# Second-half y operands copied from the transpose banks by ScalarE, with the t sums renumbered and the first splits reordered

A Trainium2 kernel in raw Bass, reviewed for correctness before it was run.

## The reference

~~~python
import jax, jax.numpy as jnp
from jax import lax
import numpy as np
D_MODEL = 2048
BATCH = 1
SEQ = 512
DEPTH = 2
N_EVEN = (DEPTH + 1) // 2
N_ODD = DEPTH // 2
W_A = D_MODEL // 2
W_B = D_MODEL // 2
HEAD_DIM = 64
CONV_A = 3
CONV_B = 31
W_C = D_MODEL
POOL_WINDOWS = (2, 4, 8, 16)
N_POOL_GROUPS = len(POOL_WINDOWS)
G_C = W_C // N_POOL_GROUPS
EVEN_IN = 4 * W_A + 3 * W_B
ODD_IN = 2 * W_C
EPS = 1e-6
kernel_name = "hybrid_shortconv_conformer_pool_sandwich"
def _rmsnorm(x, g):
    xf = x.astype(jnp.float32)
    r = lax.rsqrt(jnp.mean(xf * xf, axis=-1, keepdims=True) + EPS)
    return (xf * r).astype(x.dtype) * g
def _layernorm(x, g, b):
    xf = x.astype(jnp.float32)
    mu = jnp.mean(xf, axis=-1, keepdims=True)
    var = jnp.mean(jnp.square(xf - mu), axis=-1, keepdims=True)
    return ((xf - mu) * lax.rsqrt(var + EPS)).astype(x.dtype) * g + b
def _causal_dwconv(x, w):
    k, c = w.shape
    return lax.conv_general_dilated(
        x, w[:, None, :].astype(x.dtype), window_strides=(1,),
        padding=[(k - 1, 0)], dimension_numbers=("NWC", "WIO", "NWC"),
        feature_group_count=c)
def _causal_pool_means(v):
    s = v.shape[1]
    cs = jnp.cumsum(v.astype(jnp.float32), axis=1)
    pos = jnp.arange(1, s + 1, dtype=jnp.int32)
    outs = []
    for win, c in zip(POOL_WINDOWS, jnp.split(cs, N_POOL_GROUPS, axis=-1)):
        shifted = jnp.pad(c, ((0, 0), (win, 0), (0, 0)))[:, :s]
        cnt = jnp.minimum(pos, win).astype(jnp.float32)[None, :, None]
        outs.append((c - shifted) / cnt)
    return jnp.concatenate(outs, axis=-1).astype(v.dtype)
def _even_mixer(h, w_in, a_conv, b_conv, b_conv_bias, b_ln_g, b_ln_b, w_out):
    p = h @ w_in
    a_x, a_b, a_c, a_z, b_val, b_gate, b_z = jnp.split(p, 7, axis=-1)
    ya = a_b * _causal_dwconv(a_c * a_x, a_conv)
    yb = b_val * jax.nn.sigmoid(b_gate)
    yb = _causal_dwconv(yb, b_conv) + b_conv_bias
    yb = jax.nn.silu(_layernorm(yb, b_ln_g, b_ln_b))
    u = jnp.concatenate([ya * jax.nn.silu(a_z), yb * jax.nn.silu(b_z)], axis=-1)
    return u @ w_out
def _odd_mixer(h, w_in, c_w, c_b, c_scale, w_out):
    p = h @ w_in
    v, z = jnp.split(p, 2, axis=-1)
    pooled = _causal_pool_means(v) - v
    bsz, s, _ = v.shape
    g = pooled.reshape(bsz, s, N_POOL_GROUPS, G_C)
    g = jnp.einsum("bsgc,gcd->bsgd", g, c_w) + c_b
    y = g.reshape(bsz, s, W_C) * c_scale
    return (y * jax.nn.silu(z)) @ w_out
def setup_inputs(seed: int = 0) -> dict:
    key = jax.random.key(seed)
    ks = jax.random.split(key, 24)
    f32 = jnp.float32
    def nrm(k, shape, scale):
        return jax.random.normal(k, shape, f32) * scale
    def gain(k, shape):
        return 1.0 + 0.05 * jax.random.normal(k, shape, f32)
    return {
        "x": jax.random.normal(ks[0], (BATCH, SEQ, D_MODEL), f32),
        "e_norm_pre": gain(ks[1], (N_EVEN, D_MODEL)),
        "e_norm_post": gain(ks[2], (N_EVEN, D_MODEL)),
        "e_w_in": nrm(ks[3], (N_EVEN, D_MODEL, EVEN_IN), D_MODEL ** -0.5),
        "e_a_conv": nrm(ks[4], (N_EVEN, CONV_A, W_A), CONV_A ** -0.5),
        "e_b_conv": nrm(ks[5], (N_EVEN, CONV_B, W_B), CONV_B ** -0.5),
        "e_b_conv_bias": nrm(ks[6], (N_EVEN, W_B), 0.02),
        "e_b_ln_g": gain(ks[7], (N_EVEN, W_B)),
        "e_b_ln_b": nrm(ks[8], (N_EVEN, W_B), 0.02),
        "e_w_out": nrm(ks[9], (N_EVEN, W_A + W_B, D_MODEL), (W_A + W_B) ** -0.5),
        "o_norm_pre": gain(ks[10], (N_ODD, D_MODEL)),
        "o_norm_post": gain(ks[11], (N_ODD, D_MODEL)),
        "o_w_in": nrm(ks[12], (N_ODD, D_MODEL, ODD_IN), D_MODEL ** -0.5),
        "o_c_w": nrm(ks[13], (N_ODD, N_POOL_GROUPS, G_C, G_C), G_C ** -0.5),
        "o_c_b": nrm(ks[14], (N_ODD, N_POOL_GROUPS, G_C), 0.02),
        "o_c_scale": gain(ks[15], (N_ODD, W_C)),
        "o_w_out": nrm(ks[16], (N_ODD, W_C, D_MODEL), W_C ** -0.5),
    }
def reference(x, e_norm_pre, e_norm_post, e_w_in, e_a_conv, e_b_conv, e_b_conv_bias,
              e_b_ln_g, e_b_ln_b, e_w_out, o_norm_pre, o_norm_post, o_w_in, o_c_w,
              o_c_b, o_c_scale, o_w_out):
    for layer in range(DEPTH):
        i = layer // 2
        if layer % 2 == 0:
            h = _rmsnorm(x, e_norm_pre[i])
            y = _even_mixer(h, e_w_in[i], e_a_conv[i], e_b_conv[i], e_b_conv_bias[i],
                            e_b_ln_g[i], e_b_ln_b[i], e_w_out[i])
            x = x + _rmsnorm(y, e_norm_post[i])
        else:
            h = _rmsnorm(x, o_norm_pre[i])
            y = _odd_mixer(h, o_w_in[i], o_c_w[i], o_c_b[i], o_c_scale[i], o_w_out[i])
            x = x + _rmsnorm(y, o_norm_post[i])
    return x
_drawn_inputs = setup_inputs
def setup_inputs(seed=0):
    import zlib
    import numpy as np
    out = dict(_drawn_inputs(seed))
    spreads = {}
    factors = {'e_b_conv_bias': 3.101, 'e_b_ln_b': 6.75}
    for name, (base, spread) in spreads.items():
        noise = np.random.default_rng([zlib.crc32(name.encode()), seed]).standard_normal(out[name].shape)
        drawn = base * np.exp(spread * noise) if base else spread * noise
        out[name] = __import__('jax').numpy.asarray(drawn.astype(out[name].dtype))
    for name, factor in factors.items():
        out[name] = (out[name] * factor).astype(out[name].dtype)
    return out
~~~

## The kernel before

This version passed the check below.

Parts that the change does not touch are left out, as marked.

~~~python
import math
from contextlib import ExitStack
import numpy as np
import concourse.bass as bass
from concourse import mybir
F32 = mybir.dt.float32
F32R = mybir.dt.float32r
BF16 = mybir.dt.bfloat16
ALU = mybir.AluOpType
ACT = mybir.ActivationFunctionType
AX = mybir.AxisListType
P = 128
D = 2048
T = 512
TT = T // P
KT = D // P
QUARTER = KT // 4
HALF = T // 2
R_BANK = 3
W_A = D // 2
CB = W_A // P
CONV_A, CONV_B = 3, 31
WINDOWS = (2, 4, 8, 16)
NG = len(WINDOWS)
EPS = 1e-6
SLAB = 2048
SLOTS = 4
RAW = 2
LOOKAHEAD = SLOTS - 1
NBLK = D // T
PAD = 32
# ... lines 32 to 36 left out
AHEAD = 6
AHEAD_SLOT = (0, 1, 2, 3, 1, 2)
PAIRS = KT
RING = 4
# ... lines 41 to 44 left out
AT_AHEAD = AT_O1 * SLOTS
AT_MAP = AT_AHEAD + AHEAD
MAP_TURN = tuple(AT_AHEAD // RAW - 15 + n for n in (3, 3, 4, 4))
KH = KT // 2
NH = D // 2
QW = KH * HALF
STEPS = 7 * 2 * 2
SLOT_AT = ({"A": 2, "B": 1, "C": 3, "D": 0}, {"A": 0, "B": 1, "C": 2, "D": 3})
FORMS = ({"a11": (1, 1), "a12": (2, 2), "n1": (3, 3), "s2": (4, 4), "s4": (5, 5), "s3": (6, 6),
# ... lines 54 to 56 left out
A_SUMS = 4
A11, A21, A12, A22 = range(4)
C11, C12, C22, C21 = A11, A21, A12, A22
SPLIT_FROM = (("c0", "c1", "c2", "c3", "b0", "b1", "b2", "b3", "c0", "c1", "c2", "c3",
# ... lines 61 to 65 left out
ADDED_FROM = ({8: "b4", 9: "b0", 10: "b1", 11: "b2"},
              {8: "b4", 9: "b0", 10: "b1", 11: "b2", 12: "b3", 13: "b4", 16: "b0", 17: "b1",
               20: "b3", 21: "b4", 22: "b0", 23: "b1", 24: "b1", 25: "b2", 26: "b3", 27: "b4"})
LOADED_TURN = ({0: 1, 1: 1, 2: 1, 3: 1, 4: 1, 5: 1, 6: 1, 7: 1, 12: 2, 13: 2, 14: 3, 15: 3,
# ... lines 70 to 72 left out
FIRST_LOADS = {"c0": 4, "c1": 4, "c2": 2, "c3": 1, "b0": 3, "b1": 3, "b2": 5, "b3": 4, "b4": 2}
FIRST_ADDS = len(ADDED_FROM[0])
T2, T3, T4 = range(3)
SUMS = 3 * 4
SUM_SLOT = {4 * j + 3 + m: 3 * j + m for j in range(4) for m in range(3)}
HALF_SLAB = SLAB // 2
X11, S1, X22, S2, X12, S4, S3 = range(7)
SWAPPED_HOME = {(S4, 1): ("z2", 0), (S2, 1): ("z1", 0), (S1, 2): ("v1", 1), (X22, 0): ("v2", 1)}
PAIR_FORMS = [*((kind, p) for kind in (S1, S4, S2, S3) for p in range(2)),
              (S1, 2), (X22, 0), (X22, 1), (S2, 2), (S4, 2), (S3, 2),
              *((kind, p - 1 if kind == X22 else p)
                for p in range(3, AHEAD) for kind in (S1, X22, S2, S4, S3)),
              *((kind, p - 1 if kind == X22 else p)
                for p in range(AHEAD, PAIRS) for kind in (X11, S1, X22, S2, X12, S4, S3)),
              (X22, PAIRS - 1)]
AT_FORM = {form: n for n, form in enumerate(PAIR_FORMS)}
EARLY_FROM = 1
HALVES = ("v1", "v2", "z1", "z2", "s3")
T_SUMS = {"y11": 1, "y21": 2, "y12": 3, "t1": 4, "y22": 5, "t2": 6, "t3": 7, "t4": 8}
T_SPLIT = {"t1": 1, "t2": 2, "t3": 3, "t4": 4}
POOLED_TILE = {j: j if j in (12, 13, 15) else 4 + j % 2
               for j in range(KT)}
POOLED_KEPT = (12, 13, 15)
POOLED_STORES = [[j for j in range(KT) if j % 2 == n and j not in POOLED_KEPT]
                 for n in range(2)]
SILU_OUT = range(8, 14)
A_X, A_B, A_C, A_Z, B_VAL, B_GATE, B_Z = (n * W_A for n in range(7))
MID = 0
POST1 = 2 * TT
SETS = 3 * TT
NORM_ORDER = (0, 2, 1, *range(3, SETS))
VECTORS = (("conv_b", CB * CONV_B), ("conv_a", CB * CONV_A), ("bias_b", CB), ("ln_g", CB),
           ("ln_b", CB), ("c_b", KT), ("c_scale", KT), ("pre", KT))
AT_VEC = {name: sum(n for _, n in VECTORS[:i]) for i, (name, _) in enumerate(VECTORS)}
NVEC = sum(n for _, n in VECTORS)
def build(nc, x, x_t, vec, e_post, e_in, e_out, o_pre, o_post, o_in, o_cw, o_out, out):
    ctx = ExitStack()
    with ctx:
# ... lines 111 to 117 left out
        def sem(name):
            return ctx.enter_context(nc.semaphore(name))
# ... lines 120 to 153 left out
        t1_lo = sb("t1_lo", [P, SLAB], F32R, at=scratch_at + 12 * T * 4)
        kept = sb("kept", [P, 2, HALF], at=diagonals_at)
        sums = sb("sums", [P, 2, HALF], at=junk_at)
        second_p5 = sb("second_p5", [P, HALF])
        sig, a_c, csum, mean, vsum, sq, _, x_rstd2, ln_rstd, sz0, sz1, x_rstd = (
            scratch[:, n * T:(n + 1) * T] for n in range(12))
# ... lines 160 to 180 left out
        y_hi, y_lo = ({name: form[:, n * SLAB:(n + 1) * SLAB]
                       for n, name in enumerate(("y11", "y21", "y12", "y22"))}
                      for form in (form_hi, form_lo))
        t_hi = {"t1": t1_hi[:, :], "t2": w_hi[:, 0, :], "t4": w_hi[:, 3, :], "t3": y_hi["y12"]}
        t_lo = {"t1": t1_lo[:, :], "t2": w_lo[:, 0, :], "t4": w_lo[:, 3, :], "t3": y_lo["y12"]}
        glu, prod = shifted[:, 0, :], shifted[:, 1, :]
        v_row, sum_a, sum_b = (shifted[:, n, :] for n in range(3))
# ... lines 188 to 191 left out
        s3_buffer = [rows[:, n:n + 2, :].rearrange("p a c -> p (a c)") for n in (14, 12)]
        t_sum = {**{name: rows[:, n:n + 4, :].rearrange("p a c -> p (a c)")
                    for name, n in (("t1", 0), ("y12", 4), ("t3", 4), ("y22", 8))},
                 "y11": shared["b1"], "t2": shared["c2"], "y21": shared["c3"], "t4": shared["c3"]}
        bank = [ctx.enter_context(nc.psum_tensor(f"bank{b}", [P, T], F32)) for b in range(8)]
        x_mid = nc.dram_tensor("x_mid", [T, D], F32, kind="Internal").ap()
        e_sums = nc.dram_tensor("e_sums", [3, 4, P, SLAB], F32, kind="Internal").ap()
        pair_sums = nc.dram_tensor("pair_sums", [4, AHEAD, P, HALF_SLAB], F32,
                                   kind="Internal").ap()
        pooled_rows = nc.dram_tensor("pooled_rows", [KT, P, T], F32, kind="Internal").ap()
        silu_rows = nc.dram_tensor("silu_rows", [KT, P, T], F32, kind="Internal").ap()
# ... lines 203 to 219 left out
        resid_loaded = [sem(f"resid_loaded{t}") for t in range(TT)]
        mid_stored = sem("mid_stored")
        out_stored = sem("out_stored")
        consts_set = sem("consts_set")
        pool_done = sem("pool_done")
        raw_loaded = [sem(f"raw_loaded{s}") for s in range(RAW)]
        hi_ready = sem("hi_ready")
        lo_ready = sem("lo_ready")
        slab_done = sem("slab_done")
        h_used = sem("h_used")
        bank_free = [sem(f"bank_free{b}") for b in range(8)]
        transposed = sem("transposed")
        stat_ready = sem("stat_ready")
        mid_squared = sem("mid_squared")
        mean_squared = sem("mean_squared")
        rstd_ready = sem("rstd_ready")
        normed = sem("normed")
        h_hi_ready = sem("h_hi_ready")
        dve_done = sem("dve_done")
        seeded_b = sem("seeded_b")
        seeded_a = sem("seeded_a")
        conv_done = sem("conv_done")
        csum_ready = sem("csum_ready")
        vsum_ready = sem("vsum_ready")
        ln_rstd_ready = sem("ln_rstd_ready")
        diagonals_ready = sem("diagonals_ready")
        ln_scaled = sem("ln_scaled")
        ln_silu = sem("ln_silu")
        gated = sem("gated")
        x_mid_ready = sem("x_mid_ready")
        v_used = sem("v_used")
        pool_hi_ready = sem("pool_hi_ready")
        t_summed = sem("t_summed")
        t_hi_ready = sem("t_hi_ready")
        t_lo_ready = sem("t_lo_ready")
        early_loaded = {kind: sem(f"early_loaded{kind}") for kind in (X11, S1, X12, X22)}
        early_summed = sem("early_summed")
# ... lines 257 to 313 left out
        def done(n):
            return n + SLOTS
        def uses4(b, part, n=0):
            mid = E1A // 2 + (0 if b == 7 else 1)
            return {"stat": E1A // 2, "mid": mid, "map": mid + TT}[part] + n
        def first_bank(c):
            return 4 if c % 2 == 0 else 0
# ... lines 321 to 375 left out
        FIRST = (AT_E2 * SLOTS, AT_MAP + SLOTS)
# ... lines 377 to 382 left out
        def _(sp):
# ... lines 384 to 622 left out
            def load_map(g):
                load_free(g, o_cw[g].rearrange("(k p) n -> p k n", p=P))
            sp.wait_ge(normed, 2 * TT)
            sp.wait_ge(mid_stored, 2 * 16 * TT)
            load_form(S1, 0)
            load_form(S1, 1)
# ... lines 629 to 633 left out
            load_form(S2, 1)
            sp.wait_ge(t_lo_ready, T_SPLIT["t1"])
            sp.wait_ge(t_summed, T_SUMS["t2"])
            load_form(S1, 2)
            load_form(X22, 0)
            for f, (kind, p) in enumerate(PAIR_FORMS):
                if p == PAIRS - 1 and kind in (S2, X12, S4, S3, X22):
                    continue
                if f == 2:
                    sp.wait_ge(t_summed, T_SUMS["t3"])
                    load_form(X22, 1)
                    load_form(S1, 3)
# ... lines 646 to 709 left out
            piece(1, o_out, "c2", 0, 0, 1, 0)
            sp.wait_ge(bank_free[7], uses4(7, "map", 0) + 2)
            piece(1, o_out, "c3", 0, 0, 1, 1)
            sp.wait_ge(bank_free[3], AT_O1 + 3)
# ... lines 714 to 716 left out
            piece(1, o_out, "b3", 1, 0, 1, 1)
            sp.wait_ge(bank_free[7], uses4(7, "map", 1) + 2)
            piece(1, o_out, "b1", 1, 0, 0, 1)
            sums_loads(o_out)
# ... lines 721 to 746 left out
        def _(pool):
# ... lines 748 to 774 left out
            for c in range(CB):
# ... lines 776 to 778 left out
                pool.wait_ge(csum_ready, c + 1)
            pool.wait_ge(bank_free[4], uses4(4, "stat") + 2)
            pool.wait_ge(early_stored, 16 * 4 * AHEAD)
            for c in range(CB):
# ... lines 783 to 789 left out
                pool.wait_ge(vsum_ready, c + 1)
            pool.wait_ge(bank_free[5], uses4(5, "stat") + 2)
            nc.gpsimd.tensor_tensor(token_power[:, :], token_var[:, :],
                                    minus_half[:, 0:1].to_broadcast([P, TT]),
                                    ALU.pow).then_inc(ln_rstd_ready, 1)
            powers(MID, 2 * TT)
            pool.wait_ge(normed, 2 * TT)
            nc.gpsimd.memset(shifted[:, :, 0:PAD], 0.0).then_inc(pads_set, 1)
            pool.wait_ge(pads_set, 1)
# ... lines 799 to 833 left out
        def _(pe):
# ... lines 835 to 861 left out
            def transposes(t, row):
                for j in range(4):
                    pe.wait_ge(normed, 2 * t + j // 2 + 1)
                    pe.wait_ge(bank_free[4 + j], uses4(4 + j, "mid", t) + 1)
                    for i in range(4):
                        k = 4 * j + i
# ... lines 868 to 907 left out
            pe.wait_ge(csum_ready, CB)
            pe.wait_ge(bank_free[4], uses4(4, "stat") + 1)
            nc.tensor.matmul(bank[4][:, :], ones[:, :], csum, start=True, stop=True)\
                .then_inc(stat_ready, 1)
            with pe.Fori(E1A + 1, E1A + E1B - 1) as i:
                feature_major(i, operand)
            pe.wait_ge(vsum_ready, CB)
            pe.wait_ge(bank_free[5], uses4(5, "stat") + 1)
            for t in range(TT):
                last = nc.tensor.matmul(bank[5][:, t:t + 1], vsum[:, t * P:(t + 1) * P],
                                        ones[:, 0:1], start=True, stop=True)
            last.then_inc(stat_ready, 1)
            feature_major(E1A + E1B - 1, operand)
            pe.wait_ge(diagonals_ready, 2 * TT)
            pe.wait_ge(bank_free[6], uses4(6, "stat") + 1)
            nc.tensor.matmul(bank[6][:, :], ones[:, :], ln_diagonals,
                             start=True, stop=True)\
                .then_inc(stat_ready, 1)
# ... lines 926 to 930 left out
            def form(layer, slot, k, tt):
                first = SLOT_AT[layer][slot] * QW + k * HALF + tt * P
                return form_hi[:, first:first + P], form_lo[:, first:first + P]
            def four(layer, dst, slot, s, tt, fresh):
# ... lines 935 to 978 left out
                                pe.wait_ge(a_lo_ready, FORMS[layer]["a22"][0])
                            last = four(layer, y_bank(nb, tt), "A", s, tt, False)
                            if tt == 1:
                                last.then_inc(slab_done, 1)
                            elif p == 1:
                                last.then_inc(chain_done, 1)
                        between(tt, nb)
            def first_transposes(tt, nb):
                if tt == 0:
                    transposes(nb, x_resid[nb])
            def mid_split(h, k):
                if k % QUARTER == 0:
                    b = 4 + k // QUARTER
                    pe.wait_ge(bank_free[b], uses4(b, "mid", (h + 1) * TT // 2) + 1)
            def ahead_slab(q):
                pe.wait_ge(lo_ready, AT_AHEAD + q + 1)
                pe.wait_ge(bank_free[q],
                           AT_O1 + 1 if q < SLOTS else uses4(q, "mid", TT) + 1)
                for k in range(KT):
                    if (q, k) == (SLOTS - 1, KH):
                        transposes(3, x_resid[3])
                    if q == 0:
                        mid_split(0, k)
                    m = h_halves[0][:, 0, k, :], h_halves[1][:, 0, k, :]
                    last = product(pair_bank(q, 0 if k < KH else 2),
                                   weights(AHEAD_SLOT[q], k, P), m, k == 0, k % KH == KH - 1,
                                   True)
                last.then_inc(slab_done, 1)
            projection(0, AT_E2 + 1, lambda b: uses4(b, "mid") + 1, first_transposes)
            for q in range(AHEAD):
                ahead_slab(q)
                if q == 0:
                    transposes(2, x_resid[2])
            def half_product(kind, p, dst, m, fresh):
                f = AT_FORM[kind, p]
                pe.wait_ge(form_lo_ready, f + 1)
                hi, lo = ring(w_hi, f), ring(w_lo, f)
                for k in range(KH):
                    last = product(dst, (hi[:, k * P:(k + 1) * P], lo[:, k * P:(k + 1) * P]),
                                   (m[0][:, k * HALF:(k + 1) * HALF],
                                    m[1][:, k * HALF:(k + 1) * HALF]),
                                   fresh and k == 0, k == KH - 1, True)
                last.then_inc(form_done, 1)
            def y_part(name):
                return y_hi[name], y_lo[name]
            def t_part(name):
                pe.wait_ge(t_lo_ready, T_SPLIT[name])
                return t_hi[name], t_lo[name]
            def pair_bank_free(p, n, evicted):
                if (p, n) == (AHEAD + 1, 2):
                    pe.wait_ge(v12_ready, AHEAD - 1)
                elif p < AHEAD + 2:
                    early = n + (4 if p % 2 else 0)
                    pe.wait_ge(z21_silu, early + 1)
                    pe.wait_ge(v11_ready, early + 1)
                else:
                    pe.wait_ge(evicted, p - 1)
            def last_of_pair(p):
                pe.wait_ge(z22_ready, p + 1)
                half_product(X22, p, pair_bank(p, 0), t_part("t4"), False)
            def product_s1(p):
                if p < 2:
                    pe.wait_ge(bank_free[6 + p], uses4(6 + p, "mid", TT) + 1)
                else:
                    pe.wait_ge(v12_ready, p - 1)
                half_product(S1, p, pair_bank(p, 1), t_part("t1"), True)
            def product_s2(p):
                pe.wait_ge(p1_kept, p + 1)
                if p < AHEAD:
                    pe.wait_ge(v11_ready, p + 1)
                half_product(S2, p, pair_bank(p, 0), t_part("t2"), False)
            def product_s4(p):
                pe.wait_ge(p5_kept, p + 1)
                half_product(S4, p, pair_bank(p, 1), y_part("y22"), False)
            def product_s3(p):
                pe.wait_ge(p1_p6_kept, p + 1)
                half_product(S3, p, pair_bank(p, 0), t_part("t3"), False)
            for p in range(2):
                product_s1(p)
            for p in range(2):
                product_s4(p)
            for p in range(2):
# ... lines 1061 to 1071 left out
            for p in range(AHEAD, PAIRS):
                y, u, w = (pair_bank(p, n) for n in range(3))
                pair_bank_free(p, 0, z21_silu)
                half_product(X11, p, y, y_part("y11"), True)
                pair_bank_free(p, 1, v12_ready)
                half_product(S1, p, u, t_part("t1"), True)
                last_of_pair(p - 1)
                product_s2(p)
                pair_bank_free(p, 2, v11_ready)
                half_product(X12, p, w, y_part("y21"), True)
                product_s4(p)
                product_s3(p)
            for g in range(NG):
# ... lines 1085 to 1090 left out
                for k in range(4):
# ... lines 1092 to 1094 left out
                    for m in range(4):
                        b = half + m
                        if k == 0:
                            used = uses4(b, "map", g // 2) if half else AT_O1 + g // 2
                            pe.wait_ge(bank_free[b], used + 1)
                        w = (w_hi[:, g, k * T + m * P:k * T + (m + 1) * P],
                             w_lo[:, g, k * T + m * P:k * T + (m + 1) * P])
                        last = product(bank[b][:, :], w, operand(4 * g + k), k == 0, k == 3)
                last.then_inc(slab_done, 1)
            projection(1, AT_O2 + 2, lambda b: uses4(b, "map", 2) + 1, lambda tt, nb: None)
        @block.scalar
        def _(act):
# ... lines 1107 to 1111 left out
            def split(slot, n, turn):
                act.wait_ge(raw_loaded[slot % RAW], turn * 16)
                act.wait_ge(slab_done, done(n - SLOTS) + 1)
                nc.scalar.activation(w_hi[:, slot, :], raw[:, slot % RAW, :], ACT.Copy)\
                    .then_inc(hi_ready, 1)
            def split_ahead(step, q, skipped=0):
# ... lines 1118 to 1120 left out
            def h_rounded(t):
                for j in range(4):
                    act.wait_ge(transposed, 4 * t + j + 1)
                    nc.scalar.activation(
                        h_halves[0][:, t // 2, 4 * j:4 * j + 4, t % 2 * P:(t % 2 + 1) * P],
                        bank[4 + j][:, :].rearrange("p (k c) -> p k c", c=P), ACT.Copy)\
                        .then_inc(h_hi_ready, 1)
            def x_rounded(k):
                nc.scalar.activation(h_hi[:, k, :], rows[:, k, :], ACT.Identity, bias=0.0,
                                     scale=col("pre", k)).then_inc(x_hi_ready, 1)
            def first_split(q, j):
                act.wait_ge(first_loaded[q % RAW][j], 16 * (q // RAW + 1))
                part = slice(j * T, (j + 1) * T)
                nc.scalar.activation(w_hi[:, q, part], raw[:, q % RAW, part], ACT.Copy)\
                    .then_inc(first_hi, 1)
            def x_square(t):
# ... lines 1137 to 1202 left out
            def high(layer, s):
                act.wait_ge(slab_done, done(FIRST[layer] + s - SLOTS) + 1)
                nc.scalar.activation(w_hi[:, s % SLOTS, :], buffers[layer][SPLIT_FROM[layer][s]],
                                     ACT.Copy).then_inc(hi_ready, 1)
            def high_ready(layer, s):
                if s in LOADED_TURN[layer]:
# ... lines 1209 to 1326 left out
            def mid_squares(t):
                for n, c in enumerate((C11, C12) if t < 2 else (C21, C22)):
# ... lines 1329 to 1338 left out
                    act.dma_start(x_mid[t * P:(t + 1) * P, n * NH:(n + 1) * NH]
                                  .rearrange("p (k c) -> p k c", c=HALF), c_half(c, t % 2))\
                        .then_inc(mid_stored, 16)
            high_ready(0, 24)
            high_ready(0, 25)
# ... lines 1344 to 1348 left out
            c_squares(0, C22, 1, c22_ready, 10)
            h_rounded(0)
            act.dma_start(x_resid[3], x[3 * P:4 * P, :]).then_inc(resid_loaded[3], 16)
            last_squares(0, 0)
            h_rounded(1)
            split_ahead(AT_O1 - 1, 1, STEPS)
            mid_squares(2)
            split_ahead(AT_O1 - 1, 2, STEPS)
            last_squares(0, 1)
            split_ahead(AT_O1 - 1, 3, STEPS)
            split_ahead(AT_O1, 0, STEPS)
            mid_squares(3)
            h_rounded(2)
            def ahead_split(q):
                act.wait_ge(raw_loaded[q % RAW], (AT_AHEAD // RAW - 15 + q // RAW) * 16)
                act.wait_ge(slab_done, done(AT_AHEAD + q - 3) + 1)
                nc.scalar.activation(w_hi[:, AHEAD_SLOT[q], :], raw[:, q % RAW, :], ACT.Copy)\
                    .then_inc(hi_ready, 1)
            ahead_split(4)
            h_rounded(3)
            ahead_split(5)
            def t_high(name):
                act.wait_ge(t_summed, T_SUMS[name])
                nc.scalar.activation(t_hi[name], t_sum[name], ACT.Copy).then_inc(t_hi_ready, 1)
            def form_high(f):
                kind, p = PAIR_FORMS[f]
                if f < RING:
                    act.wait_ge(slab_done, done(AT_AHEAD + 4 + f // 2 + 1))
                else:
                    act.wait_ge(form_done, f - RING + 1)
                if p < AHEAD or kind in (X11, X12, X22):
                    name, n = form_home(kind, p)
                    act.wait_ge(half_loaded[name][n], 16 * half_turn(kind, p))
                elif kind == S1:
                    act.wait_ge(s1_summed, p - AHEAD + 1)
                elif kind == S2:
                    act.wait_ge(s2_summed, p - AHEAD + 1)
                elif kind == S4:
                    act.wait_ge(s4_summed, p - AHEAD + 1)
                elif kind == S3:
                    act.wait_ge(s3_summed, p - AHEAD + 1)
                nc.scalar.activation(ring(w_hi, f), form_source(kind, p), ACT.Copy)\
                    .then_inc(form_hi_ready, 1)
            def keep_p1(p):
                act.wait_ge(v11_ready, p)
                nc.scalar.activation(p1, pair_bank(p, 0), ACT.Copy).then_inc(p1_kept, 1)
            def keep(f):
                kind, p = PAIR_FORMS[f]
# ... lines 1397 to 1400 left out
                elif kind == S1:
                    act.wait_ge(form_done, f + 1)
                    if p != 1:
                        act.wait_ge(z22_ready, p)
                    nc.scalar.activation(p5_of(p), u, ACT.Copy).then_inc(p5_kept, 1)
                elif (kind, p) == (S4, 0):
                    keep_p1(1)
                elif kind == S3 and 1 <= p < AHEAD - 1:
                    keep_p1(p + 1)
                elif kind == S2:
                    act.wait_ge(form_done, f + 1)
                    act.wait_ge(v12_ready, p)
                    nc.scalar.activation(p1_p6, y, ACT.Copy).then_inc(p1_p6_kept, 1)
            def silu_halves(p):
                j = p
                act.wait_ge(form_done, AT_FORM[X22, p] + 1)
                if j in SILU_OUT and j - 2 in SILU_OUT:
                    act.wait_ge(silu_stored[j % 2], 16 * ((j - SILU_OUT[0]) // 2))
                nc.scalar.activation(silu_row(j)[:, 0:HALF], pair_bank(p, 0), ACT.Silu)\
                    .then_inc(z21_silu, 1)
                act.wait_ge(z22_ready, p + 1)
                nc.scalar.activation(silu_row(j)[:, HALF:T], z22_of(p), ACT.Silu)\
                    .then_inc(z22_silu, 1)
            def silu_scaled(p):
                j = p
                act.wait_ge(z21_silu, p + 1)
                act.wait_ge(z22_silu, p + 1)
                nc.scalar.activation(silu_row(j), silu_row(j), ACT.Identity, bias=0.0,
                                     scale=col("c_scale", j)).then_inc(z_ready, 1)
            def pooled_rounded(g):
                used = ((X11, "y11"), (X12, "y21"), (S3, "y12"), (S4, "y22"))[g][0]
                act.wait_ge(form_done, AT_FORM[used, PAIRS - 1] + 1)
                act.wait_ge(pooled_loaded[g], 16)
                if g == NG - 1:
                    act.wait_ge(v_used, KT + 1)
                for k in range(4 * g, 4 * g + 4):
                    nc.scalar.activation(h_hi[:, k, :], rows[:, k, :], ACT.Copy)\
                        .then_inc(pool_hi_ready, 1)
            def map_split(g, f):
                act.wait_ge(form_done, f + 1)
                split(g, AT_MAP + g, MAP_TURN[g])
            act.wait_ge(slab_done, done(AT_AHEAD) + 1)
            keep_p1(0)
            form_high(0)
            t_high("t1")
            form_high(1)
            form_high(2)
            t_high("t2")
            form_high(3)
            last_form = len(PAIR_FORMS) - 1
            for f in range(last_form):
                kind, p = PAIR_FORMS[f]
                if kind == X22:
                    silu_halves(p)
                else:
                    keep(f)
                if f + RING <= last_form:
                    form_high(f + RING)
                if kind == X22:
                    silu_scaled(p)
                elif (kind, p) == (S4, 0):
                    t_high("t3")
                elif (kind, p) == (S2, 0):
                    t_high("t4")
                if p == PAIRS - 1:
                    if kind == S2:
# ... lines 1467 to 1472 left out
            def mapped_rounded(g):
                for m in range(4):
                    b = 4 + m if g % 2 else m
                    used = uses4(b, "map", g // 2) if g % 2 else AT_O1 + g // 2
                    act.wait_ge(bank_free[b], used + 2)
                first = g % 2 * QW // 2
# ... lines 1479 to 1503 left out
        def _(dve):
# ... lines 1505 to 1521 left out
            def h_rest(t):
                for j in range(4):
# ... lines 1524 to 1526 left out
                    nc.vector.tensor_tensor(
                        h_halves[1][at], bank[4 + j][:, :].rearrange("p (k c) -> p k c", c=P),
                        f32(h_halves[0][at]), ALU.subtract).then_inc(bank_free[4 + j], 1)
            def make_diagonals(dst):
# ... lines 1531 to 1703 left out
            dve.wait_ge(stat_ready, 3)
            nc.vector.tensor_copy(ln_rstd, bank[6][:, :]).then_inc(bank_free[6], 1)
            dve.wait_ge(bank_free[6], uses4(6, "stat") + 2)
            def a_low(layer, slot, first, src, n):
                width = src.shape[1] * HALF
# ... lines 1709 to 1868 left out
            def mid_scaled(t):
# ... lines 1870 to 1872 left out
                for m, c in enumerate((C11, C12) if t < 2 else (C21, C22)):
                    nc.vector.scalar_tensor_tensor(
                        out=chunks(x_resid[t][:, m * NH:(m + 1) * NH]), in0=c_half(c, t % 2),
                        scalar=rstd[:, n:n + 1], in1=chunks(gain_next[:, m * NH:(m + 1) * NH]),
                        op0=ALU.mult, op1=ALU.mult).then_inc(normed, 1)
            def mid_mean(t):
                dve.wait_ge(mid_squared, 4 * t + 4)
# ... lines 1880 to 1918 left out
            for nb in range(2):
                dve.wait_ge(bank_free[2 * nb + 1], AT_O1 + 1)
            def y_joined(name):
                dve.wait_ge(t_summed, T_SUMS[name] - 1)
                nc.vector.tensor_tensor(t_sum[name], f32(y_hi[name]), f32(y_lo[name]), ALU.add)\
                    .then_inc(t_summed, 1)
            def ahead_low(q):
# ... lines 1926 to 1929 left out
            for j in range(4):
                dve.wait_ge(bank_free[4 + j], uses4(4 + j, "mid", 2) + 1)
            y_joined("y11")
            split_ahead(AT_O1 - 1, 3)
            mid_added(3)
# ... lines 1935 to 1938 left out
            dve.wait_ge(transposed, 4 * 3)
            y_joined("y21")
            ahead_low(4)
            h_rest(3)
# ... lines 1943 to 1947 left out
                        dst[:, PAD:], src[:, PAD:], src[:, PAD - step:PAD - step + T],
                        ALU.add))
                    src, step = dst, 2 * step
            def pooled(j, window):
                src = (sum_b, sum_a)[WINDOWS.index(window) % 2 == 0]
                start = src[:, PAD:PAD + window]
                rest = slice(PAD + window, PAD + T)
                at = POOLED_TILE[j]
                if j not in POOLED_KEPT and pooled_stores(j) > 1:
                    dve.wait_ge(pooled_stored[j % 2], 16 * (pooled_stores(j) - 1))
                nc.vector.scalar_tensor_tensor(
                    out=rows[:, at, window:], in0=src[:, rest], scalar=1.0 / window,
                    in1=v_of(j)[:, rest], op0=ALU.mult, op1=ALU.subtract)
                link(nc.vector.tensor_tensor(start, start, inv_count[:, 0:window], ALU.mult))
                nc.vector.tensor_tensor(rows[:, at, 0:window], start,
                                        v_of(j)[:, PAD:PAD + window], ALU.subtract)\
                    .then_inc(v_used, 1)
            def t_joined(name, first, second):
                dve.wait_ge(t_summed, T_SUMS[name] - 1)
                nc.vector.tensor_tensor(t_sum[name], t_sum[first], t_sum[second], ALU.subtract)\
                    .then_inc(t_summed, 1)
            def t_low(name):
                dve.wait_ge(t_hi_ready, T_SPLIT[name])
                nc.vector.tensor_tensor(t_lo[name], t_sum[name], f32(t_hi[name]), ALU.subtract)\
                    .then_inc(t_lo_ready, 1)
            def form_low(f):
                kind, p = PAIR_FORMS[f]
                dve.wait_ge(form_hi_ready, f + 1)
                nc.vector.tensor_tensor(ring(w_lo, f), form_source(kind, p), f32(ring(w_hi, f)),
                                        ALU.subtract).then_inc(form_lo_ready, 1)
            def pair_sum(dst, first, second, op, p, summed):
                nc.vector.tensor_tensor(form_source(dst, p), first, form_source(second, p), op)\
                    .then_inc(summed, 1)
            def prepared(f):
                form_low(f)
                kind, p = PAIR_FORMS[f]
                if p < AHEAD:
# ... lines 1985 to 2000 left out
            def v11(p):
# ... lines 2002 to 2004 left out
                dve.wait_ge(v_used, p if 1 <= p < AHEAD - 1 else p + 1)
                nc.vector.tensor_tensor(v_of(p)[:, PAD:PAD + HALF], p1, pair_bank(p, 2), ALU.add)\
                    .then_inc(v11_ready, 1)
            def v12(p):
                dve.wait_ge(form_done, AT_FORM[S4, p] + 1)
                dve.wait_ge(p1_p6_kept, p + 1)
                nc.vector.tensor_tensor(v_of(p)[:, PAD + HALF:], p1_p6, pair_bank(p, 1), ALU.add)\
                    .then_inc(v12_ready, 1)
            def pair_pooled(p):
# ... lines 2014 to 2017 left out
                    dve.wait_ge(v11_ready, p + 1)
                    dve.wait_ge(v12_ready, p + 1)
                    window_sum(window)
                pooled(p, window)
            def z22_sum(p):
                dve.wait_ge(form_done, AT_FORM[S3, p] + 1)
                dve.wait_ge(p5_kept, p + 1)
                if p > 1:
                    dve.wait_ge(z22_silu, p)
                nc.vector.tensor_tensor(z22_of(p), p5_of(p), pair_bank(p, 0), ALU.add)\
                    .then_inc(z22_ready, 1)
            def map_low(g):
                split(g, AT_MAP + g)
            def pooled_low(first, last):
                dve.wait_ge(pool_hi_ready, last)
                nc.vector.tensor_tensor(h_lo[:, first:last, :], rows[:, first:last, :],
                                        f32(h_hi[:, first:last, :]), ALU.subtract)\
                    .then_inc(pool_lo_ready, 1)
            dve.wait_ge(mid_stored, 2 * 16 * TT)
            for j in range(4):
                dve.wait_ge(bank_free[4 + j], uses4(4 + j, "mid", TT) + 1)
            y_joined("y12")
            ahead_low(5)
            t_joined("t1", "y12", "y11")
            prepared(0)
            t_low("t1")
            prepared(1)
            y_joined("y22")
            prepared(2)
            t_joined("t2", "y22", "t1")
            v11(0)
            t_low("t2")
            prepared(3)
            last_form = len(PAIR_FORMS) - 1
            for f in range(last_form):
                kind, p = PAIR_FORMS[f]
                if kind == S3:
                    z22_sum(p)
                if f + RING <= last_form:
                    prepared(f + RING)
                if (kind, p) == (S1, 1):
                    t_joined("t3", "y22", "y12")
                elif (kind, p) == (S4, 0):
                    v11(1)
                    t_low("t3")
                elif (kind, p) == (S4, 1):
                    t_joined("t4", "y21", "t2")
                elif (kind, p) == (S2, 0):
                    v12(0)
                elif (kind, p) == (S2, 1):
                    v12(1)
                    t_low("t4")
                elif (kind, p) == (S3, 0):
                    pair_pooled(0)
# ... lines 2072 to 2092 left out
            def group(g):
# ... lines 2094 to 2097 left out
                for m in range(4):
                    j, b = 4 * g + m, (4 + m if g % 2 else m)
                    nc.vector.scalar_tensor_tensor(
                        out=rows[:, j, :], in0=bank[b][:, :], scalar=col("c_b", j),
                        in1=silu_z[:, j, :], op0=ALU.add, op1=ALU.mult)\
                        .then_inc(bank_free[b], 1)
# ... lines 2104 to 2108 left out
            def finished(t, dst, first, gains):
                width = dst.shape[1] * HALF
                dve.wait_ge(c_gained, 8 + gains)
                nc.vector.scalar_tensor_tensor(
# ... lines 2113 to 2134 left out
            for b in range(8):
                dve.wait_ge(bank_free[b], uses4(b, "map", 2) + 1 if b >= 4 else AT_O2 + 2)
            projection(1)
            low(1, 25)
# ... lines 2139 to 2172 left out
def kernel(**inputs):
# ... lines 2174 to 2197 left out
    aps = [nc.dram_tensor(name, a.shape, F32, kind="ExternalInput").ap()
           for name, a in arrays.items()]
    result = nc.dram_tensor("out", (T, D), F32, kind="ExternalOutput").ap()
# ... lines 2201 to 2204 left out
~~~

## The change

The change takes the rebuilding of `y12` and `y22` off VectorE. ScalarE copies both straight from the PSUM banks that hold the transposes of token tiles 2 and 3, instead of VectorE adding the high and low parts. A new semaphore `y_copied` tells PE when a bank may be overwritten and tells VectorE when the sums `t1` to `t4` may read the copies. `T_SUMS` loses its entries for `y12` and `y22`, and the first high and low splits are reordered so that `t1` and `t2` are ready sooner.

~~~diff
--- before.py
+++ after.py
@@ -87,9 +87,10 @@
               (X22, PAIRS - 1)]
 AT_FORM = {form: n for n, form in enumerate(PAIR_FORMS)}
 EARLY_FROM = 1
 HALVES = ("v1", "v2", "z1", "z2", "s3")
-T_SUMS = {"y11": 1, "y21": 2, "y12": 3, "t1": 4, "y22": 5, "t2": 6, "t3": 7, "t4": 8}
+T_SUMS = {"y11": 1, "y21": 2, "t1": 3, "t2": 4, "t3": 5, "t4": 6}
+Y_COPIED = {"t1": 6, "t2": 8, "t3": 8, "t4": 8}
 T_SPLIT = {"t1": 1, "t2": 2, "t3": 3, "t4": 4}
 POOLED_TILE = {j: j if j in (12, 13, 15) else 4 + j % 2
                for j in range(KT)}
 POOLED_KEPT = (12, 13, 15)
@@ -234,8 +235,9 @@
         mean_squared = sem("mean_squared")
         rstd_ready = sem("rstd_ready")
         normed = sem("normed")
         h_hi_ready = sem("h_hi_ready")
+        y_copied = sem("y_copied")
         dve_done = sem("dve_done")
         seeded_b = sem("seeded_b")
         seeded_a = sem("seeded_a")
         conv_done = sem("conv_done")
@@ -993,10 +995,13 @@
             def ahead_slab(q):
                 pe.wait_ge(lo_ready, AT_AHEAD + q + 1)
                 pe.wait_ge(bank_free[q],
                            AT_O1 + 1 if q < SLOTS else uses4(q, "mid", TT) + 1)
+                if q >= SLOTS:
+                    pe.wait_ge(y_copied, q + 1)
                 for k in range(KT):
                     if (q, k) == (SLOTS - 1, KH):
+                        pe.wait_ge(y_copied, 4)
                         transposes(3, x_resid[3])
                     if q == 0:
                         mid_split(0, k)
                     m = h_halves[0][:, 0, k, :], h_halves[1][:, 0, k, :]
@@ -1038,8 +1043,9 @@
                 half_product(X22, p, pair_bank(p, 0), t_part("t4"), False)
             def product_s1(p):
                 if p < 2:
                     pe.wait_ge(bank_free[6 + p], uses4(6 + p, "mid", TT) + 1)
+                    pe.wait_ge(y_copied, 7 + p)
                 else:
                     pe.wait_ge(v12_ready, p - 1)
                 half_product(S1, p, pair_bank(p, 1), t_part("t1"), True)
             def product_s2(p):
@@ -1363,11 +1369,23 @@
                 act.wait_ge(raw_loaded[q % RAW], (AT_AHEAD // RAW - 15 + q // RAW) * 16)
                 act.wait_ge(slab_done, done(AT_AHEAD + q - 3) + 1)
                 nc.scalar.activation(w_hi[:, AHEAD_SLOT[q], :], raw[:, q % RAW, :], ACT.Copy)\
                     .then_inc(hi_ready, 1)
+            def y_copy(t):
+                for j in range(4):
+                    act.wait_ge(bank_free[4 + j], uses4(4 + j, "mid", t) + 1)
+                    y = t_sum[("y12", "y22")[j // 2]].rearrange("p (k c) -> p k c", c=HALF)
+                    nc.scalar.activation(
+                        y[:, j % 2 * 4:j % 2 * 4 + 4, t % 2 * P:(t % 2 + 1) * P],
+                        bank[4 + j][:, :].rearrange("p (k c) -> p k c", c=P), ACT.Copy)\
+                        .then_inc(y_copied, 1)
             ahead_split(4)
+            act.wait_ge(mid_stored, 2 * 16 * TT)
+            act.wait_ge(normed, 2 * TT)
+            y_copy(2)
             h_rounded(3)
             ahead_split(5)
+            y_copy(3)
             def t_high(name):
                 act.wait_ge(t_summed, T_SUMS[name])
                 nc.scalar.activation(t_hi[name], t_sum[name], ACT.Copy).then_inc(t_hi_ready, 1)
             def form_high(f):
@@ -1440,13 +1458,13 @@
                 act.wait_ge(form_done, f + 1)
                 split(g, AT_MAP + g, MAP_TURN[g])
             act.wait_ge(slab_done, done(AT_AHEAD) + 1)
             keep_p1(0)
+            t_high("t1")
             form_high(0)
-            t_high("t1")
+            t_high("t2")
             form_high(1)
             form_high(2)
-            t_high("t2")
             form_high(3)
             last_form = len(PAIR_FORMS) - 1
             for f in range(last_form):
                 kind, p = PAIR_FORMS[f]
@@ -1962,8 +1980,9 @@
                 nc.vector.tensor_tensor(rows[:, at, 0:window], start,
                                         v_of(j)[:, PAD:PAD + window], ALU.subtract)\
                     .then_inc(v_used, 1)
             def t_joined(name, first, second):
+                dve.wait_ge(y_copied, Y_COPIED[name])
                 dve.wait_ge(t_summed, T_SUMS[name] - 1)
                 nc.vector.tensor_tensor(t_sum[name], t_sum[first], t_sum[second], ALU.subtract)\
                     .then_inc(t_summed, 1)
             def t_low(name):
@@ -2032,22 +2051,17 @@
                 dve.wait_ge(pool_hi_ready, last)
                 nc.vector.tensor_tensor(h_lo[:, first:last, :], rows[:, first:last, :],
                                         f32(h_hi[:, first:last, :]), ALU.subtract)\
                     .then_inc(pool_lo_ready, 1)
-            dve.wait_ge(mid_stored, 2 * 16 * TT)
-            for j in range(4):
-                dve.wait_ge(bank_free[4 + j], uses4(4 + j, "mid", TT) + 1)
-            y_joined("y12")
             ahead_low(5)
             t_joined("t1", "y12", "y11")
             prepared(0)
             t_low("t1")
             prepared(1)
-            y_joined("y22")
+            t_joined("t2", "y22", "t1")
             prepared(2)
-            t_joined("t2", "y22", "t1")
+            t_low("t2")
             v11(0)
-            t_low("t2")
             prepared(3)
             last_form = len(PAIR_FORMS) - 1
             for f in range(last_form):
                 kind, p = PAIR_FORMS[f]
~~~

## The check

The check is the build for the chip, then a run in the instruction-level simulator with its race detector on. The run must end, and the outputs must be finite and agree with the reference within bounds. The ways it can end:

A. it passes
B. a data race: two accesses to the same memory (SBUF, PSUM or DRAM) that nothing orders, a PSUM bank conflict among them
C. a semaphore race: a wait that different increments can meet, or an increment or clear that is not ordered with a wait and can change what the wait sees
D. deadlock or hang: instructions wait on each other for ever, whether the build finds the cycle, the simulator stops, or the run times out
E. NaN or inf turns up in an output or on the way
F. wrong values: finite, but they differ from the reference by more than the check allows
G. a read of memory that was never written or still holds another tile's data, or an access out of bounds
H. the build refuses the kernel: no space, an operand or instruction that the hardware rules do not allow, or a check of the builder such as low-precision accumulation
I. the chip stops the program with an error

## The review, before the run

**Layout of the copies: safe.** `h_halves` is indexed by token half, k and column. `y12` is therefore k 0..7 and `y22` is k 8..15 of the second half. `("y12", "y22")[j // 2]` with chunks `j % 2 * 4` and columns `t % 2 * P` matches that. Copying fp32 differs from hi + lo only by rounding.

**Counts of `y_copied`: safe.** It rises 4 for t=2 and 4 for t=3.
- PE waits 4 before `transposes(3)`.
- It waits 5 and 6 before ahead slabs 4 and 5 (banks 4, 5), and 7 and 8 before `product_s1(0)` and `product_s1(1)` (banks 6, 7).
- `Y_COPIED["t1"]` = 6 covers both `y12` copies of t=3; 8 covers `y22`.

**Rows under the copies.** ScalarE waits `mid_stored` and `normed` before writing, so the stores and `mid_scaled` have finished with that region. VectorE inherits this through `y_copied`. `t3` overwrites `y12` only after reading it.

**Bank reads.** `y_copy(t)` waits `bank_free[4 + j]` at `uses4(4 + j, "mid", t) + 1`. PE waits for the same value before `transposes(t)`, so it holds before `h_rest(t)` runs. The value after `h_rest(t)` is one higher, as `mapped_rounded` shows with `used + 2`. `y_copy(3)` and `h_rest(3)` may therefore read one bank with nothing ordering them. The Trainium skill's PSUM page counts read against read as a collision. Whether the detector flags it is uncertain; in time, `ahead_split(5)` probably separates the two.

**Early loads.** `y22` is now written before forms 0 and 1 are consumed; before, it came after `prepared(1)`. SP loads `S1,0` and `S1,1` behind the same two waits. If the omitted lines place a half buffer in rows 8 to 11, that load races with the copy. The visible code does not settle this.

**Order of the first splits: the least trusted place.** `t_summed` now counts `y11`=1, `y21`=2, `t1`=3, `t2`=4, all incremented by VectorE.

ScalarE now runs:
1. `t_high("t1")`, waits `t_summed` ≥ 3
2. `form_high(0)`, raises `form_hi_ready` to 1
3. `t_high("t2")`, waits `t_summed` ≥ 4
4. `form_high(1)`, raises `form_hi_ready` to 2

VectorE runs:
1. `t_joined("t1", "y12", "y11")`, raises `t_summed` to 3
2. `prepared(0)`, waits `form_hi_ready` ≥ 1
3. `t_low("t1")`, waits `t_hi_ready` ≥ 1
4. `prepared(1)`, whose `form_low(1)` does `dve.wait_ge(form_hi_ready, f + 1)`, that is ≥ 2
5. `t_joined("t2", "y22", "t1")`, raises `t_summed` to 4

ScalarE step 3 needs VectorE step 5. That sits behind VectorE step 4, which needs ScalarE step 4, which sits behind ScalarE step 3. This is a closed cycle. No other visible instruction raises `t_summed` or `form_hi_ready` here; the `y_joined("y12")` and `y_joined("y22")` calls are gone.

The old order was consistent: `t_high("t2")` followed `form_high(2)`, and `t_joined("t2")` followed `prepared(2)`. The ScalarE split moved ahead by two forms, but the VectorE sum moved ahead by only one.

The rest stalls behind the cycle. PE `product_s1(1)` needs `form_lo_ready` ≥ 2, and SP stands at `sp.wait_ge(t_summed, T_SUMS["t2"])`.

**Earlier waits: no cycle found.** Of PE's ahead slabs, `ahead_split(4)` needs only 0 and 1. `y_copy(2)` needs `normed` from `mid_scaled(3)`, which precedes `transposes(3)` in any case. So the engines do reach the cycle, unless one of the two possible races above is reported first.

Chances: A 1%, B 28%, C 2%, D 64%, E 1%, F 2%, G 1%, H 1%, I 0%.

Forecast: D

## The result

The version failed with a data race.

~~~text
PsumBankConflict: PSUM bank conflict (core 0): Activation READ(bank4) and the earlier DVE READ(bank4) both use PSUM bank 4, partitions 0-31, and nothing orders them: the earlier instruction is DVE instruction #604 and engine Activation is only synchronized with DVE instructions through #601. Two engines may not access one 2048-byte PSUM bank within the same 32-partition quadrant at the same time, reads included and whether or not their bytes overlap (here partitions 0-127 on DVE and 0-127 on Activation): the bank is one single-ported RAM per partition and the hardware does not arbitrate. On trn2 the NEFF runs to completion and NRT reports TRAINIUM_NC_ERROR_TYPE_PSUM_COLLISION (NRT_EXEC_COMPLETED_WITH_ERR, code 1004), a colliding read can return corrupted data and a colliding Activation or DVE write is mostly dropped; measured for every pairing of a PE write, an Activation read or write and a DVE read or write in one block, clean across quadrants and across banks. Order the two with a semaphore wait, or put them on different banks. (neuron-cc's scheduler fences such pairs, in a pass concourse does not run; Tile serializes the accesses to each PSUM bank.)
Prior Instruction I-10480 : DVE TensorTensor wait:S[h_hi_ready]>=13 out=[dt.float32r@h_lo_50_set+4224:[[8192, 128], [256, 4], [1, 128]]] in=[dt.float32@bank4_set:[[512, 128], [1, 512]], dt.float32@h_hi_49_set+4224:[[8192, 128], [256, 4], [1, 128]]] op=AluOpType.subtract  update:S[bank_free4]++1
Current Instruction I-8357 : ACT Activation wait:S[bank_free4]>=9 out=[dt.float32@rows_51_set+2176:[[8192, 128], [256, 4], [1, 128]]] in=[dt.float32@bank4_set:[[512, 128], [1, 512]], 0, 1, 0] func=ActivationFunctionType.Copy  update:S[y_copied]++1
~~~

## The repair

A later version passed the same check. Against the failing version:

~~~diff
--- before.py
+++ after.py
@@ -1366,19 +1366,19 @@
             mid_squares(3)
             h_rounded(2)
             def ahead_split(q):
                 act.wait_ge(raw_loaded[q % RAW], (AT_AHEAD // RAW - 15 + q // RAW) * 16)
                 act.wait_ge(slab_done, done(AT_AHEAD + q - 3) + 1)
                 nc.scalar.activation(w_hi[:, AHEAD_SLOT[q], :], raw[:, q % RAW, :], ACT.Copy)\
                     .then_inc(hi_ready, 1)
             def y_copy(t):
                 for j in range(4):
-                    act.wait_ge(bank_free[4 + j], uses4(4 + j, "mid", t) + 1)
+                    act.wait_ge(bank_free[4 + j], uses4(4 + j, "mid", t + 1) + 1)
                     y = t_sum[("y12", "y22")[j // 2]].rearrange("p (k c) -> p k c", c=HALF)
                     nc.scalar.activation(
                         y[:, j % 2 * 4:j % 2 * 4 + 4, t % 2 * P:(t % 2 + 1) * P],
                         bank[4 + j][:, :].rearrange("p (k c) -> p k c", c=P), ACT.Copy)\
                         .then_inc(y_copied, 1)
             ahead_split(4)
             act.wait_ge(mid_stored, 2 * 16 * TT)
             act.wait_ge(normed, 2 * TT)
             y_copy(2)
@@ -2048,24 +2048,24 @@
             def map_low(g):
                 split(g, AT_MAP + g)
             def pooled_low(first, last):
                 dve.wait_ge(pool_hi_ready, last)
                 nc.vector.tensor_tensor(h_lo[:, first:last, :], rows[:, first:last, :],
                                         f32(h_hi[:, first:last, :]), ALU.subtract)\
                     .then_inc(pool_lo_ready, 1)
             ahead_low(5)
             t_joined("t1", "y12", "y11")
+            t_joined("t2", "y22", "t1")
             prepared(0)
             t_low("t1")
             prepared(1)
-            t_joined("t2", "y22", "t1")
+            t_low("t2")
             prepared(2)
-            t_low("t2")
             v11(0)
             prepared(3)
             last_form = len(PAIR_FORMS) - 1
             for f in range(last_form):
                 kind, p = PAIR_FORMS[f]
                 if kind == S3:
                     z22_sum(p)
                 if f + RING <= last_form:
                     prepared(f + RING)
~~~

## Which parts matter

Each of these was run through the same check:

- only the part of the repair at lines 1375 to 1375 (from `act.wait_ge(bank_free[4 + j], uses4(4 + j, "mid", t) + 1)`) of the failing version: deadlocked ("DeadlockException: Deadlock detected! / simulate(): machine quiescent with 42 timeline(s) still parked — deadlock: /   core 0 I-10497: parked on SemWait { wait: SyncWait { sync_type: semaphore, id: 199, ant_name: Some("form_hi_ready"), wait_mode: sem_ge_imm, wait_value: Some(2), wait_reg: None }, receive_overhead_ns: 7 }")
- only the part of the repair at lines 2057 to 2057 (from `prepared(0)`) of the failing version: failed with a data race, as before
- only the part of the repair at lines 2060 to 2062 (from `t_joined("t2", "y22", "t1")`) of the failing version: failed with a data race, as before
- the repair without its part at lines 1375 to 1375 (from `act.wait_ge(bank_free[4 + j], uses4(4 + j, "mid", t) + 1)`) of the failing version: failed with a data race, as before
- the repair without its part at lines 2057 to 2057 (from `prepared(0)`) of the failing version: deadlocked ("DeadlockException: Deadlock detected! / simulate(): machine quiescent with 44 timeline(s) still parked — deadlock: /   core 0 I-10497: parked on SemWait { wait: SyncWait { sync_type: semaphore, id: 199, ant_name: Some("form_hi_ready"), wait_mode: sem_ge_imm, wait_value: Some(2), wait_reg: None }, receive_overhead_ns: 7 }")
- the repair without its part at lines 2060 to 2062 (from `t_joined("t2", "y22", "t1")`) of the failing version: failed with a data race ("RaceCondition: Single-core race (core 0) / WRITE(rows_51) without proper synchronization with prior op READ(rows_51) which is DVE instruction #614, but this WRITE is only synchronized with DVE instructions through #612. The current op is SDMA packets on HWDGE queue of SP (qSPDynamicHW) engines 0,1,2,3,4,5,6,7,8,9,10,11,12,13,14,15 (#202 on engine 0). / Prior Instruction I-10503 : DVE TensorTensor wait:S[t_summed]>=3 out=[dt.float32@scratch_55_set:[[8192, 128], [1, 2048]]] in=[dt.float32@rows_51_set+4096:[[8192, 128], [1, 2048]], dt.float32@rows_51_set:[[")

## Why

**The fault.** In `y_copy(t)`, ScalarE reads bank `4 + j` after `act.wait_ge(bank_free[4 + j], uses4(4 + j, "mid", t) + 1)`. PE waits for the same value in `transposes(t, row)` before it fills that bank. The wait is therefore already met when the bank is filled, and it says nothing about the other reader, VectorE's `h_rest(t)`.

The tool's two instructions can be placed by counting.
- `h_rounded` raises `h_hi_ready` by 4 per tile, so a wait for 13 belongs to tile 3, j = 0. The output offset agrees: 4224 = 4096 + 128, the second half and the second 128 columns. I-10480 is `h_rest(3)`, j = 0.
- The ScalarE output is rows + 2176 = 4·512 + 128, which is `y12` at `t % 2` = 1. I-8357 is `y_copy(3)`, j = 0.
- Its wait is `bank_free4` ≥ 9. `h_rest(3)` itself raises `bank_free4`, and only 10 would show that it had finished.

ScalarE's order is `h_rounded(3)`, `ahead_split(5)`, `y_copy(3)`. `h_rounded(3)` releases `h_rest(3)` through `h_hi_ready`, and nothing comes back before the copy reads the bank. `ahead_split(5)` waits for `slab_done` of ahead slab 2, and `transposes(3)` is issued only inside slab 3. Two engines thus read bank 4 unordered, which is the message.

**The repair of the race.** Line 1375 now waits for `uses4(4 + j, "mid", t + 1) + 1`, the count after `h_rest(t)`: 10 for bank 4 at t = 3. This orders the reads by a semaphore and is a cure. Each run without it gives the same race.

**The other parts.** They have nothing to do with this race. They remove a second fault behind it, which the run with line 1375 alone shows.
- ScalarE runs `t_high("t1")`, `form_high(0)`, `t_high("t2")`, `form_high(1)`.
- VectorE runs `t_joined("t1", "y12", "y11")`, `prepared(0)`, `t_low("t1")`, `prepared(1)`, `t_joined("t2", "y22", "t1")`.
- VectorE's `prepared(1)` waits for `form_hi_ready` ≥ 2, which `form_high(1)` gives. ScalarE stands before that at `t_high("t2")`, waiting for `t_summed` ≥ 4. That comes from `t_joined("t2", ...)`, which stands after `prepared(1)`.

The parked wait shown, `form_hi_ready` ≥ 2, fits.

The insertion at 2057 moves the join ahead of `prepared(0)`. Lines 2060 to 2062 delete the old join and move `t_low("t2")`. They must go together:
- Without 2057, no join of `t2` is left, and the same wait parks.
- Without 2060 to 2062, the join runs twice. SP passes `sp.wait_ge(t_summed, T_SUMS["t2"])` on the first join and may load into `rows` while the second reads it. The tool's instruction, with inputs at rows + 4096 and rows + 0, fits that second join. That race belongs to the half repair.

**Why the race comes first.** `t_joined("t1", ...)` waits for `y_copied` ≥ 6, so the cycle closes only after the bank 4 and bank 5 copies of tile 3.

**Not settled.** The message names `y_copy(3)` and not the earlier `y_copy(2)`, but the code as printed does not show how `y_copy(2)` is ordered with `h_rest(2)`; the middle of VectorE's program is left out. Which instruction is #601, and whether the two reads overlap in time, is not shown either.

## On a chip

It can do harm: the Trainium skill's PSUM page reports that a ScalarE read and a VectorE read overlapping on one bank and quadrant raise the collision error, with status 1004, and mostly return wrong data. Whether these two reads overlap in time on a chip was not run; `ahead_split(5)` lies between the release and the copy. The code also holds a wait cycle a little later, which the simulator reported as a deadlock once the race was repaired.

## The review in hindsight

The review named the cause exactly: the wait value is the one PE uses, the value after `h_rest(t)` is one higher, and `y_copy(3)` and `h_rest(3)` may read one bank unordered. It then gave B 28% and forecast D.

The step that went wrong is "Whether the detector flags it is uncertain; in time, `ahead_split(5)` probably separates the two." Likely distance in time was weighed where only ordering counts. `ahead_split(5)` waits for ahead slab 2, while `transposes(3)` is issued in slab 3, so it gives no order with `h_rest(3)`. The PSUM page counts read against read as a collision.

The review allowed that a race might be "reported first", but did not work out which fault is met first. `Y_COPIED["t1"]` = 6 puts the bank 4 copy of tile 3 before `t_joined("t1", ...)`, and so before the cycle. Program order alone settles that the race precedes the deadlock.

The deadlock itself was real and correctly derived: the run with only line 1375 repaired parks at the `form_hi_ready` wait it predicted. The suspicion about early loads into the `y22` rows was not borne out; the full repair passes with no change to those loads.

## What to carry to other kernels

When a second engine starts to read a PSUM bank, order it against the existing reader as well as against the writer, because reads of one bank and quadrant by two engines at the same time collide. Check that the semaphore value waited for is the one reached after the other reader's increment; a value that the writer already needed before the fill proves nothing about that reader's read of the new contents. Distance in time is no order. Where two faults are found, follow program order to see which is met first, and expect the second to appear once the first is repaired.
